# Rescheduling of the attention loop's Strassen input sums, the output projection's remainder order and the final RMSNorm result across the Vector, Scalar and GpSimd engines

A Trainium2 kernel in raw Bass, reviewed for correctness before it was run.

## The reference

~~~python
import jax, jax.numpy as jnp
from jax import lax
import numpy as np
D_MODEL = 1024
BATCH = 1
SEQ = 512
DEPTH = 2
N_MIXERS = 2
N_CONV_LAYERS = (DEPTH + 1) // 2
N_ATTN_LAYERS = DEPTH // 2
CONV_WIDTH = 3
N_HEADS = 16
HEAD_DIM = D_MODEL // N_HEADS
GRID_W = 64
WIN_H_MAX = 8
WIN_W = 16
D_FF = 4 * D_MODEL
NORM_EPS = 1e-6
kernel_name = "hybrid_shortconv_natten2d_encoder"
def rmsnorm(x, g):
    xf = x.astype(jnp.float32)
    y = xf * lax.rsqrt(jnp.mean(xf * xf, axis=-1, keepdims=True) + NORM_EPS)
    return (y * g.astype(jnp.float32)).astype(x.dtype)
def short_conv_mixer(h, w_in, conv_w, w_out):
    u = h @ w_in
    gate_b, gate_c, v = jnp.split(u, 3, axis=-1)
    z = gate_c * v
    zp = jnp.pad(z, ((0, 0), (1, 1), (0, 0)))
    zc = conv_w[0] * zp[:, :-2] + conv_w[1] * zp[:, 1:-1] + conv_w[2] * zp[:, 2:]
    return (gate_b * zc) @ w_out
def neighborhood_attention_2d(h, w_qkv, rpb, w_o):
    bsz, seq, d = h.shape
    rows = seq // GRID_W
    kh = min(WIN_H_MAX, rows)
    qkv = (h @ w_qkv).reshape(bsz, rows, GRID_W, 3, N_HEADS, HEAD_DIM)
    q = qkv[:, :, :, 0] * (HEAD_DIM ** -0.5)
    k = qkv[:, :, :, 1]
    v = qkv[:, :, :, 2]
    cols = jnp.arange(GRID_W)
    row_start = jnp.clip(jnp.arange(rows) - kh // 2, 0, rows - kh)
    col_start = jnp.clip(cols - WIN_W // 2, 0, GRID_W - WIN_W)
    col_idx = col_start[:, None] + jnp.arange(WIN_W)[None, :]
    col_off = col_idx - cols[:, None] + (WIN_W - 1)
    rpb_cols = rpb[:, :, col_off]
    def row_block(args):
        q_row, r = args
        s = row_start[r]
        k_rows = lax.dynamic_slice_in_dim(k, s, kh, axis=1)
        v_rows = lax.dynamic_slice_in_dim(v, s, kh, axis=1)
        k_nb = k_rows[:, :, col_idx]
        v_nb = v_rows[:, :, col_idx]
        scores = jnp.einsum('bqhd,brqchd->bhqrc', q_row, k_nb).astype(jnp.float32)
        row_off = s + jnp.arange(kh) - r + (WIN_H_MAX - 1)
        bias = jnp.transpose(rpb_cols[:, row_off], (0, 2, 1, 3))
        scores = scores + bias[None].astype(jnp.float32)
        p = jax.nn.softmax(scores.reshape(bsz, N_HEADS, GRID_W, kh * WIN_W), axis=-1)
        p = p.reshape(bsz, N_HEADS, GRID_W, kh, WIN_W).astype(v.dtype)
        return jnp.einsum('bhqrc,brqchd->bqhd', p, v_nb)
    out = lax.map(row_block, (jnp.transpose(q, (1, 0, 2, 3, 4)), jnp.arange(rows)))
    out = jnp.transpose(out, (1, 0, 2, 3, 4)).reshape(bsz, seq, d)
    return out @ w_o
def sqrelu_mlp(h, w_up, w_down):
    a = jax.nn.relu(h @ w_up)
    return (a * a) @ w_down
def setup_inputs(seed: int = 0) -> dict:
    key = jax.random.key(seed)
    ks = jax.random.split(key, 16)
    d = D_MODEL
    f32 = jnp.float32
    nrm = lambda k, shp, s: jax.random.normal(k, shp, f32) * s
    return {
        "x": nrm(ks[0], (BATCH, SEQ, d), 1.0),
        "norm_mix": 1.0 + nrm(ks[1], (DEPTH, d), 0.05),
        "conv_w_in": nrm(ks[2], (N_CONV_LAYERS, d, 3 * d), d ** -0.5),
        "conv_w": nrm(ks[3], (N_CONV_LAYERS, CONV_WIDTH, d), CONV_WIDTH ** -0.5),
        "conv_w_out": nrm(ks[4], (N_CONV_LAYERS, d, d), d ** -0.5),
        "attn_w_qkv": nrm(ks[5], (N_ATTN_LAYERS, d, 3 * d), d ** -0.5),
        "attn_rpb": nrm(ks[6], (N_ATTN_LAYERS, N_HEADS, 2 * WIN_H_MAX - 1, 2 * WIN_W - 1), 0.5),
        "attn_w_o": nrm(ks[7], (N_ATTN_LAYERS, d, d), d ** -0.5),
        "norm_mlp": 1.0 + nrm(ks[8], (DEPTH, d), 0.05),
        "mlp_w_up": nrm(ks[9], (DEPTH, d, D_FF), d ** -0.5),
        "mlp_w_down": nrm(ks[10], (DEPTH, D_FF, d), D_FF ** -0.5),
        "norm_final": 1.0 + nrm(ks[11], (d,), 0.05),
    }
def reference(x, norm_mix, conv_w_in, conv_w, conv_w_out, attn_w_qkv, attn_rpb,
              attn_w_o, norm_mlp, mlp_w_up, mlp_w_down, norm_final):
    for i in range(DEPTH):
        h = rmsnorm(x, norm_mix[i])
        j = i // N_MIXERS
        if i % N_MIXERS == 0:
            x = x + short_conv_mixer(h, conv_w_in[j], conv_w[j], conv_w_out[j])
        else:
            x = x + neighborhood_attention_2d(h, attn_w_qkv[j], attn_rpb[j], attn_w_o[j])
        h = rmsnorm(x, norm_mlp[i])
        x = x + sqrelu_mlp(h, mlp_w_up[i], mlp_w_down[i])
    return rmsnorm(x, norm_final)
_drawn_inputs = setup_inputs
def setup_inputs(seed=0):
    import zlib
    import numpy as np
    out = dict(_drawn_inputs(seed))
    spreads = {}
    factors = {}
    for name, (base, spread) in spreads.items():
        noise = np.random.default_rng([zlib.crc32(name.encode()), seed]).standard_normal(out[name].shape)
        drawn = base * np.exp(spread * noise) if base else spread * noise
        out[name] = __import__('jax').numpy.asarray(drawn.astype(out[name].dtype))
    for name, factor in factors.items():
        out[name] = (out[name] * factor).astype(out[name].dtype)
    return out
~~~

## The kernel before

This version passed the check below.

Parts that the change does not touch are left out, as marked.

~~~python
import concourse.bass as bass
from concourse import mybir
from contextlib import ExitStack
P = 128
D = 1024
SEQ = 512
KT = D // P
HEADS = 16
HD = D // HEADS
ROWS, GW, WIN = 8, 64, 16
CHUNKS = 4
EPS = 1e-6
MLP_UNITS = 22 + 28 * (CHUNKS - 1)
W_CV = 0
W_B = 16
W_OUT = 24
W_MLP0 = 38
W_V = W_MLP0 + MLP_UNITS
W_QK = W_V + 8
W_WO = W_QK + 16
W_MLP1 = W_WO + 14
W_END = W_MLP1 + MLP_UNITS
SLOTS = 4
X_SLOTS = 4
NORMAL = ("P1", "P2", "P6", "P5", "P7", "P3", "P4")
LAST = ("P1", "P2", "P5", "P6", "P3", "P7", "P4")
INNER = ("P1", "P5", "P6", "P2", "P7", "P3", "P4")
INNER_LAST = ("P1", "P5", "P6", "P2", "P3", "P7", "P4")
WO_ORDER = ("P1", "P7", "P4", "P6", "P5", "P2", "P3")
WO_PART = {"P1": "Y11", "P7": "T3", "P4": "T4", "P6": "T2", "P5": "T1", "P2": "Y21", "P3": "Y22"}
WO_BANK = {"P1": (0, 2), "P6": (0, 2), "P7": (3, 1), "P4": (3, 1), "P5": (7, 4), "P3": (7, 4), "P2": (5, 6)}
N_SECOND = 1 + 2 * CHUNKS
ENDS = (0, CHUNKS, 2 * CHUNKS)
STARTS = (0, 1, CHUNKS + 1)
BY_UNIT = (0, 1, CHUNKS + 1)
FIRST_BANK = {"P1": 0, "P6": 0, "P7": 0, "P4": 0, "P5": 2, "P3": 2, "P2": 4}
UP_BANK = {"P1": 6, "P6": 6, "P7": 6, "P4": 6, "P5": 2, "P3": 2, "P2": 0}
X_SLOT_OF = {"P1": 0, "P2": 1, "P6": 2, "P5": 3}
TARGET = {"P1": (0, 0), "P2": (0, 0), "P6": (0, 1), "P5": (1, 1), "P7": (1, 1), "P3": (0, 1), "P4": (1, 0)}
# ... lines 40 to 50 left out
MATRIX = [(W_OUT, LAST, False)]
# ... lines 52 to 56 left out
N_MATRIX = len(MATRIX)
SEQ_ATTN = 8
Y_ROLES = ("Y11", "Y12", "Y21", "Y22")
LOAD_ORDER = ("Y12", "Y11", "Y22", "Y21")
LAST_USE = {"Y12": "P5", "T2": "P6", "Y11": "P7", "Y22": "P3", "Y21": "P4"}
# ... lines 62 to 78 left out
ROOMS = rooms_of()
def part_end(s, name):
    return MATRIX[s][0] + 2 * MATRIX[s][1].index(name) + 2
KEYS = [(0, 24), (8, 31), (24, 31), (40, 24)]
HALVES = [(0, 1), (3, 2)]
CHUNKS_OF = [[(ROWS * c0, P), (ROWS * c0 + P, ROWS * nk - P)] for c0, nk in KEYS]
PROB_W = max(2 * ROWS * (KEYS[a][1] + KEYS[b][1]) for a, b in HALVES)
BIAS_W = ROWS * (24 + 31 + 24)
MASKED = -1e30
# ... lines 88 to 102 left out
UNIT_OF_RING = [w for w in range(W_END) if ring_of(w) is not None]
# ... lines 104 to 111 left out
ADDS_WO = 16 + 12 * CHUNKS + 4
SQ_PER = (6, 6, 6, 6)
def adds_after(tc, name):
    order = order_of(tc)
    done = order[:order.index(name) + 1]
# ... lines 117 to 124 left out
def encoder(nc, x, x_tok, wave, weights, blocks, wo, small, gains, rpb, out):
    f32, f32r = mybir.dt.float32, mybir.dt.float32r
    ALU, ACT = mybir.AluOpType, mybir.ActivationFunctionType
    ctx = ExitStack()
    with ctx:
        def sb(name, shape, dt=f32):
            return ctx.enter_context(nc.sbuf_tensor(name, shape, dt))
        def sem(name):
            return ctx.enter_context(nc.semaphore(name))
# ... lines 134 to 136 left out
        with nc.sbuf_tensor("raw", [P, 6 * D], f32) as raw_all:
# ... lines 138 to 163 left out
        X_BLOCK = {"X11": hraw[:, 0:4, 0:256], "X12": hraw[:, 4:8, 0:256], "X21": hraw[:, 0:4, 256:512],
# ... lines 165 to 171 left out
        IN_A = {"P1": (0, 256), "P2": (4, 256), "P4": (4, 0), "P3": (0, 0)}
        IN_ORDER = ("P5", "P7", "P6", "P3")
# ... lines 174 to 190 left out
        V_AT = [(v_tile[0], v_tile[1]), (v_shift[0], v_shift[1]), (v_shift[1], v_shift[2]),
# ... lines 192 to 196 left out
        BIAS_AT = [0, 8 * 24, 8 * 24, 8 * 55]
# ... lines 198 to 218 left out
        banks = ctx.enter_context(nc.psum_tensor("bank", [P, 4096], f32))
# ... lines 220 to 229 left out
        V_BANKS = [(4, 5, 6, 7), (0, 1, 2, 3)]
# ... lines 231 to 243 left out
        rows_dram = nc.dram_tensor("bias_rows", [HEADS, ROWS, 31, ROWS], f32, kind="Internal").ap()
        bias_dram = nc.dram_tensor("bias_tiles", [P, HEADS, BIAS_W], f32, kind="Internal").ap()
        wo_sums = nc.dram_tensor("wo_sums", [4, P, 2 * D + 16], f32, kind="Internal").ap()[:, :, 0:2 * D]
# ... lines 247 to 375 left out
        def _(sp):
            sp.dma_start(par[:], small).then_inc(par_in, 16)
            for k in range(KT):
                sp.dma_start(xT[:, k, :], x[k]).then_inc(x_in[k], 16)
                if k:
                    sp.dma_start(raw_all[:, 4 * P * k:4 * P * (k + 1)], wave[k]).then_inc(first_in[k], 16)
            def ring_source(r):
                w = UNIT_OF_RING[r]
# ... lines 384 to 388 left out
            def load_ring(first, last):
                for r in range(first, last):
                    sp.wait_ge(w_split, UNIT_OF_RING[r - 4] + 1)
                    if UNIT_OF_RING[r] == W_WO:
                        sp.wait_ge(wo_sum, 16 * 4)
                    sp.dma_start(raw_all[:, D * (r % 4):D * (r % 4 + 1)], ring_source(r)).then_inc(raw_in[r % 4], 16)
                    if r == 16:
                        sp.wait_ge(ssq_added, KT - 1)
                        for t in range(4):
                            sp.dma_start(xs[:, t, :], x_tok[t]).then_inc(xs_in, 16)
            def load_matrix(q, roles=LOAD_ORDER):
                before = {at: role for role, at in ROOMS[q - 1].items()}
                for role in roles:
                    was = before[ROOMS[q][role]]
                    if q == SEQ_ATTN:
                        sp.wait_ge(pv_done, 2 * KT)
                        sp.wait_ge(s_lo["S4"], 2)
                    elif was != "free":
                        sp.wait_ge(w_split, part_end(q - 1, LAST_USE[was]))
                    elif q in (2, SEQ_ATTN + 1):
                        sp.wait_ge(x_lo, 19 * by_unit(1 if q == 2 else CHUNKS + 1) + 16)
                    else:
                        sp.wait_ge(w_split, part_end(q - 2, "P4"))
                    if was == "T2" and q != SEQ_ATTN:
                        sp.wait_ge(t3_in, 16 * q)
                        sp.wait_ge(t4_in, 16 * q)
                    sp.dma_start(room[ROOMS[q][role]], blocks[q, Y_ROLES.index(role)]).then_inc(y_in[role], 16)
            load_ring(4, W_OUT + 4)
            load_matrix(1)
            load_ring(W_OUT + 4, W_OUT + 8)
            for q in range(2, SEQ_ATTN):
                load_matrix(q)
            sp.wait_ge(unit_done, MATRIX[SEQ_ATTN - 1][0])
            ends = [ring_of(W_MLP1) + i for i in (-2, 0, 1, 3, 8)]
            load_ring(W_OUT + 8, ends[0])
            for i, role in enumerate(LOAD_ORDER):
                load_matrix(SEQ_ATTN, (role,))
                load_ring(ends[i], ends[i + 1])
            for q in range(SEQ_ATTN + 1, N_MATRIX):
                load_matrix(q)
            sp.wait_ge(out_act, 1)
            sp.dma_start(out[1], xn[1]).then_inc(stored, 16)
            sp.wait_ge(out_ready, 1)
            sp.dma_start(out[0], xn[0]).then_inc(stored, 16)
            sp.wait_ge(out_act, 2)
            sp.dma_start(out[2][:, 512:D], xn[2][:, 512:D]).then_inc(stored, 16)
            for t in (2, 3):
                sp.wait_ge(out_ready, t)
                sp.dma_start(out[t][:, 0:512], xn[t][:, 0:512]).then_inc(stored, 16)
            sp.wait_ge(stored, 16 * 5)
        @block.gpsimd
        def _(pool):
            def add_sums(q):
                at = ROOMS[q]
                pool.wait_ge(t_sum, 2 * q + 2)
                pool.wait_ge(w_split, part_end(q, "P1"))
                pool.dma_start(room[at["Y11"]], room[at["T2"]], accum_op=ALU.add).then_inc(t3_in, 16)
                pool.wait_ge(w_split, part_end(q, "P2"))
                pool.dma_start(room[at["Y21"]], room[at["T2"]], accum_op=ALU.add).then_inc(t4_in, 16)
            def load_bias(j):
                if j > 1:
                    pool.wait_ge(s_free, 2 * (j - 1))
                pool.dma_start(head_bias[j % 2], bias_dram[:, 2 * j:2 * j + 2, :]).then_inc(bias_in[j % 2], 16)
# ... lines 452 to 466 left out
            for role in LOAD_ORDER:
                pool.dma_start(room[ROOMS[0][role]], blocks[0, Y_ROLES.index(role)]).then_inc(y_first[role], 16)
            pool.dma_start(gb[:], gains).then_inc(gb_in, 16)
            pool.wait_ge(rows_in, 16 * ROWS)
            pool.wait_ge(masked_out, 16 * KT)
# ... lines 472 to 500 left out
                pool.wait_ge(v_got, 4 * (half + 1))
                f = slice(512 * half, 512 * half + 512)
                for s in range(4):
                    if s:
                        pool.dma_start(v_shift[s - 1][HD:P, f], v_tile[s][0:HD, f]).then_inc(v_in, 16)
                    pool.dma_start(v_shift[s][0:HD, f], v_tile[s][HD:P, f]).then_inc(v_in, 16)
            pool.wait_ge(tiles_in, 16 * 3 * WIN)
            pool.wait_ge(tr_done, 16)
            for j in range(KT):
                load_bias(j)
            for q in range(SEQ_ATTN, N_MATRIX):
                add_sums(q)
            last = N_SECOND - 1
            pool.wait_ge(gb_in, 16)
            pool.wait_ge(xb_lo, 7 * by_block(last) + 7)
            for f, name in ((0, "P2"), (1, "P3")):
                at = slice(512 * f, 512 * f + 512)
                for t in range(2):
                    pool.wait_ge(adds, adds_after(last, name) - 1 + t)
                    pool.tensor_tensor(xg[t][:, at], xs[:, t, at], gb[:, at], ALU.mult).then_inc(xg_ready, 1)
            for t in range(2):
                pool.wait_ge(adds, adds_after(last, "P7") - 3 + t)
                pool.tensor_tensor(xw[t], xs[:, 2 + t, 512:D], gb[:, 512:D], ALU.mult).then_inc(xw_ready, 1)
        @block.tensor
        def _(pe):
            def three(dst, sh, sl, mh, ml, start, stop, again=False):
                nc.tensor.matmul(dst, sh, mh, start=start, stop=False, skip_group_check=again)
                nc.tensor.matmul(dst, sh, ml, start=False, stop=False, skip_group_check=again)
                return nc.tensor.matmul(dst, sl, mh, start=False, stop=stop, skip_group_check=again)
            def unit(w, b, half=None, ready=None, ks=range(KT)):
                wh, wl = first_form(wh_all, w), first_form(wl_all, w)
                cols = slice(0, SEQ) if half is None else slice(256 * half, 256 * half + 256)
                pe.wait_ge(w_split, w + 1)
                for k in ks:
                    if ready is not None:
                        pe.wait_ge(a_ready, ready + max(k + 1, 2))
                    last = three(bank[b][:, cols], wh[:, k, :], wl[:, k, :], a_h[:, k, cols], a_l[:, k, cols],
# ... lines 538 to 549 left out
            def second(tc):
                order = order_of(tc)
                for pos, name in enumerate(order):
                    w = second_first(tc) + 2 * pos
                    b = first_bank(tc, name)
                    if name == "P1":
                        pe.wait_ge(adds, adds_before(tc))
                        if tc == 0:
                            pe.wait_ge(h_ready, 6)
# ... lines 559 to 566 left out
                    if name == "P6":
                        pe.wait_ge(adds, adds_after(tc, "P1"))
                    if name == "P7":
                        pe.wait_ge(adds, adds_after(tc, "P6"))
                    if name == "P3":
                        pe.wait_ge(adds, adds_after(tc, "P5"))
                    if name == "P4":
                        pe.wait_ge(adds, adds_after(tc, "P3" if tc in ENDS else "P7"))
                    fresh = (name in ("P1", "P5") or (name == "P2" and tc in STARTS) or
                             (name == "P4" and tc in ENDS))
# ... lines 577 to 605 left out
            def up_seven(n, c):
# ... lines 607 to 609 left out
                for pos, name in enumerate(order):
# ... lines 611 to 615 left out
                    if name == "P2":
                        pe.wait_ge(adds, adds_before(1 + CHUNKS * n + c))
                    if name in IN_ORDER:
                        pe.wait_ge(in_lo, 4 * n + IN_ORDER.index(name) + 1)
# ... lines 620 to 777 left out
            for i in range(4, 8):
                values_unit(W_V + i, range(4), V_BANKS[1], None).then_inc(unit_done, 1)
            pe.wait_ge(v_got, 4)
            unit(W_QK, q_bank(0))
# ... lines 782 to 811 left out
            values(0, j)
            pe.wait_ge(adds, ADDS_WO + 4)
            pe.wait_ge(hh_lo, 7)
            o_blocks("P4", range(3))
            values(1, j)
            pe.wait_ge(hh_lo, 8)
            o_blocks("P4", (3,))
            pe.wait_ge(adds, ADDS_WO + 2)
            pe.wait_ge(s_lo["S2"], 2)
            o_blocks("P6", range(4))
            pe.wait_ge(s_lo["S1"], 2)
            pe.wait_ge(attn_free, 4)
            o_blocks("P5", range(4))
            pe.wait_ge(hh_lo, 9)
            o_blocks("P2", range(4))
            pe.wait_ge(adds, ADDS_WO + 12)
            pe.wait_ge(s_lo["S4"], 2)
            pe.wait_ge(w_split, W_MLP1)
            for k in range(4):
# ... lines 831 to 838 left out
        def _(act):
# ... lines 840 to 851 left out
            def x_sums(tc, k):
                act.wait_ge(s_ready, 4 * by_unit(tc) + k + 1)
                if tc and k == 0:
                    act.wait_ge(unit_done, product_end(tc - 1, 6))
                nc.scalar.activation(x_part(tc, pos_of(tc, "P6"), False)[:, k, :], S2[:, k, :], ACT.Copy).then_inc(x_hi, 1)
                nc.scalar.activation(x_part(tc, pos_of(tc, "P5"), False)[:, k, :], S1[:, k, :], ACT.Copy).then_inc(x_hi, 1)
            def x_rest(tc, pos):
                src = {"P7": hraw[:, 0:4, 256:512], "P3": hraw[:, 4:8, 0:256], "P4": hraw[:, 4:8, 256:512]}[order_of(tc)[pos]]
# ... lines 860 to 867 left out
            def root(n, half):
                act.wait_ge(var_ready, 1 + 2 * (n - 1) + half + 1)
                at = slice(2 * half, 2 * half + 2)
                nc.scalar.activation(nrm[:, 2, at], nrm[:, 1, at], ACT.Sqrt).then_inc(std_ready, 1)
            def normalised(n, t):
                act.wait_ge(rms_ready, 2 * (n - 1) + t // 2 + 1)
                nc.scalar.activation(xn[t], xs[:, t, :], ACT.Copy, scale=nrm[:, 5, t:t + 1]).then_inc(xn_even, 1)
            def last_root(t):
                act.wait_ge(var_ready, 9)
                act.wait_ge(sq_acc, sum(SQ_PER) - 1 + t)
                nc.scalar.activation(nrm[:, 2, 2 + t:3 + t], sqa[:, 3, 0, 2 + t:3 + t], ACT.Sqrt, scale=1.0 / D,
                                     bias=nrm[:, 0, 2 + t:3 + t]).then_inc(std_ready, 1)
            def last_result(t):
                act.wait_ge(xw_ready, t + 1)
                act.wait_ge(rms_ready, 8 + t)
                nc.scalar.activation(xn[2 + t][:, 512:D], xw[t], ACT.Copy, scale=nrm[:, 5, 2 + t:3 + t]).then_inc(out_act, 1)
            def a_round(n, half):
                at = slice(256 * half, 256 * half + 256)
                for k in range(KT):
                    act.wait_ge(tr_done, 8 * (n - 1) + 4 * half + k // 2 + 1)
                    src = bank[norm_banks(n, half)[k // 2]][:, 256 * (k % 2):256 * (k % 2) + 256]
                    nc.scalar.activation(a_h[:, k, at], src, ACT.Copy, scale=gain(n, k)).then_inc(a_hi, 1)
            def x_block(tc, name):
                pos = pos_of(tc, name)
# ... lines 892 to 937 left out
            def negate(i):
                act.wait_ge(wo_in, 16 * (i + 1))
                nc.scalar.activation(negated, negated, ACT.Copy, scale=-1.0).then_inc(wo_neg, 1)
            def second(tc):
                first, n = second_first(tc), {0: 1, CHUNKS: 2, 2 * CHUNKS: 4}.get(tc)
                order = order_of(tc)
                for pos in range(7 if n is None else 5):
# ... lines 945 to 955 left out
                        if pos == pos_of(tc, "P6"):
                            x_rest(tc, 6)
                    elif pos < 3:
                        x_block(tc, order[pos + 3])
                if n is None:
                    return
                act.wait_ge(sqa_zero, 1)
                act.wait_ge(adds, adds_after(tc, "P3"))
                squares(n, 0, None)
                squares(n, 1, None)
                root(n, 0)
                hi(first + 14)
                if n < 4:
                    normalised(n, 0)
                else:
                    act.wait_ge(xg_ready, 4)
                    act.wait_ge(rms_ready, 7)
                    nc.scalar.activation(xn[1], xg[1], ACT.Copy, scale=nrm[:, 5, 1:2]).then_inc(out_act, 1)
                hi(first + 15)
                if n < 4:
                    a_round(n, 0)
                act.wait_ge(adds, adds_after(tc, "P7") - 2)
                squares(n, 2, 1)
                squares(n, 3, 1)
                hi(first + 16)
                for t in range(2):
                    act.wait_ge(adds, adds_after(tc, "P7") + t + 1)
                    squares(n, 2 + t, 0)
                    if n == 4:
                        last_root(t)
                        last_result(t)
                if n == 4:
                    act.wait_ge(out_act, 3)
                    act.dma_start(out[3][:, 512:D], xn[3][:, 512:D]).then_inc(stored_act, 16)
                    act.wait_ge(stored_act, 16)
                    return
                root(n, 1)
                hi(first + 17)
                normalised(n, 2)
                a_round(n, 1)
            def mlp(n):
                tc = 1 + CHUNKS * n
                for m in range(KT):
                    w = up_unit(n, m)
                    act.wait_ge(unit_done, w + 1)
                    nc.scalar.activation(hraw[:, m, :], bank[up_bank(n, m)][:], ACT.Relu).then_inc(relu_done, 1)
                    hi(w + 4)
                    act.wait_ge(relu_done, 8 * n + m + 1)
# ... lines 1004 to 1019 left out
            for k in range(KT):
                act.wait_ge(x_in[k], 16)
                nc.scalar.activation(a_h[:, k, :], xT[:, k, :], ACT.Copy, scale=gain(0, k)).then_inc(a_hi, 1)
                if k:
                    act.wait_ge(first_in[k], 16)
# ... lines 1025 to 1055 left out
            def round_q(j):
                act.wait_ge(unit_done, W_QK + 2 * j + 1)
                nc.scalar.activation(q_h, bank[q_bank(j)][:], ACT.Copy, scale=HD ** -0.5).then_inc(qk_hi, 1)
            def round_k(j):
                act.wait_ge(unit_done, W_QK + 2 * j + 2)
                nc.scalar.activation(k_h, bank[k_bank(j)][:], ACT.Copy).then_inc(qk_hi, 1)
            round_q(0)
# ... lines 1063 to 1065 left out
            for j in range(KT):
                def exps(half):
# ... lines 1068 to 1074 left out
                    last.then_inc(exp_done, 1)
                def evacuate(half):
                    act.wait_ge(t_done, 2 * j + (half + 1))
                    nc.scalar.activation(probT[half][:, 0:512], tposed[0][:], ACT.Copy).then_inc(pt_ready, 1)
                def s3_round(k):
                    act.wait_ge(s3_ready, k + 1)
                    nc.scalar.activation(h_h[:, k, 0:256], s3_room[:, k, :], ACT.Copy).then_inc(s3_hi, 1)
                def s_round(name, ks):
                    nc.scalar.activation(s_part(name, False)[:, ks, :], s_raw[name][:, ks, :], ACT.Copy).then_inc(s_hi[name], 1)
                exps(0)
                exps(1)
                if j == KT - 1:
                    break
                act.wait_ge(s_done, 2 * j + 2)
                round_q(j + 1)
                hi(W_QK + 2 * j + 6)
                if 0 < j < 5:
                    s3_round(j - 1)
                evacuate(0)
                round_k(j + 1)
                evacuate(1)
                hi(W_QK + 2 * j + 7)
                act.wait_ge(pv_done, 2 * j + 2)
                if j < 4:
                    nc.scalar.activation(h_raw[:, j, :], attn_out[:], ACT.Copy).then_inc(raw_h, 1)
                    nc.scalar.activation(h_h[:, j, 256:512], attn_out[:, 256:512], ACT.Copy).then_inc(hh_hi, 1)
                else:
                    nc.scalar.activation(h_h[:, j, :], attn_out[:], ACT.Copy).then_inc(hh_hi, 1)
            hi(W_WO + 4)
            act.wait_ge(attn_free, 3)
            act.wait_ge(unit_done, W_WO)
            s_round("S2", slice(0, 3))
            evacuate(0)
            hi(W_WO + 5)
# ... lines 1109 to 1123 left out
            for w in range(W_WO + 9, W_WO + 14):
                hi(w)
            act.wait_ge(adds, ADDS_WO + 12)
            squares(3, 0, None)
            squares(3, 1, None)
# ... lines 1129 to 1132 left out
            a_round(3, 0)
            act.wait_ge(adds, ADDS_WO + 16)
            squares(3, 2, 0)
            squares(3, 3, 0)
            hi(W_WO + 16)
            for t in range(2):
                act.wait_ge(adds, ADDS_WO + 17 + t)
                squares(3, 2 + t, 1)
            root(3, 1)
# ... lines 1142 to 1146 left out
        def _(dve):
# ... lines 1148 to 1170 left out
            def sums_of_x(tc, m):
# ... lines 1172 to 1174 left out
                steps[0] = steps[0] + 1
                nc.vector.tensor_tensor(S1[:, k, :], hraw[:, k, right], hraw[:, m, right], ALU.add).then_inc(chain, 1)
                x_first(tc, m)
                dve.wait_ge(chain, steps[0])
                steps[0] = steps[0] + 1
                nc.vector.tensor_tensor(S2[:, k, :], hraw[:, k, left], S1[:, k, :], ALU.subtract).then_inc(chain, 1)
                nc.vector.tensor_tensor(hraw[:, k, right], hraw[:, k, right], hraw[:, k, left], ALU.subtract)
                dve.wait_ge(chain, steps[0])
                nc.vector.tensor_tensor(hraw[:, m, left], hraw[:, m, left], S2[:, k, :], ALU.add).then_inc(s_ready, 1)
            def x_rest(tc, pos):
                src = {"P7": hraw[:, 0:4, 256:512], "P3": hraw[:, 4:8, 0:256], "P4": hraw[:, 4:8, 256:512]}[order_of(tc)[pos]]
# ... lines 1186 to 1278 left out
            def add(index, t, f, b):
                if index > 1:
                    dve.wait_ge(adds, index - 1)
                cols = slice(512 * f, 512 * f + 512)
                nc.vector.tensor_tensor(xs[:, t, cols], bank[b][:], xs[:, t, cols], ALU.add).then_inc(adds, 1)
            def evict(tc, pos):
                name = order_of(tc)[pos]
# ... lines 1286 to 1290 left out
                if tc not in ENDS:
                    before = adds_after(tc, name) - 2
                    if before > 0:
                        dve.wait_ge(adds, before)
                    dst = xs[:, 2 * half:2 * half + 2, 512 * f:512 * f + 512]
                    src = banks[:, 512 * b:512 * b + 1024].rearrange("p (t n) -> p t n", t=2)
                    nc.vector.tensor_tensor(dst, src, dst, ALU.add).then_inc(adds, 2)
                    return
                both = name == "P7"
# ... lines 1300 to 1304 left out
            def variance(n, half):
# ... lines 1306 to 1311 left out
                link(nc.vector.tensor_tensor(nrm[:, 0, at], sqa[:, n - 1, 0, at], sqa[:, n - 1, 1, at], ALU.add))
                nc.vector.tensor_scalar(nrm[:, 1, at], nrm[:, 0, at], 1.0 / D, EPS, ALU.mult, ALU.add).then_inc(var_ready, 1)
            def last_variance(t):
                dve.wait_ge(var_ready, 9)
                dve.wait_ge(sq_acc, sum(SQ_PER) - 1 + t)
                at = slice(2 + t, 3 + t)
                link(nc.vector.scalar_tensor_tensor(out=nrm[:, 1, at], in0=sqa[:, 3, 0, at], scalar=1.0 / D,
                                                    in1=nrm[:, 0, at], op0=ALU.mult, op1=ALU.add))
            def inverse_rms(n, half, at=None):
                at = at or slice(2 * half, 2 * half + 2)
                dve.wait_ge(std_ready, 1 + 2 * (n - 1) + half + 1)
# ... lines 1323 to 1326 left out
                nc.vector.scalar_tensor_tensor(out=nrm[:, 5, at], in0=nrm[:, 4, at], scalar=1.5, in1=nrm[:, 3, at],
                                               op0=ALU.add, op1=ALU.mult).then_inc(rms_ready, 1)
                dve.wait_ge(rms_ready, 2 * (n - 1) + half + 1)
            def normalised(n, t):
                nc.vector.tensor_scalar(xn[t], xs[:, t, :], nrm[:, 5, t:t + 1], None, ALU.mult).then_inc(xn_odd, 1)
            def result(t, f=slice(0, D)):
                dve.wait_ge(gb_in, 16)
                nc.vector.scalar_tensor_tensor(out=xn[t][:, f], in0=xs[:, t, f], scalar=nrm[:, 5, t:t + 1], in1=gb[:, f],
                                               op0=ALU.mult, op1=ALU.mult).then_inc(out_ready, 1)
            def a_rest(n, half):
                at = slice(256 * half, 256 * half + 256)
# ... lines 1338 to 1343 left out
            def second(tc):
# ... lines 1345 to 1371 left out
                if n is None:
                    return
                at = adds_after(tc, "P7")
                if n == 4:
                    lo(first + 13)
                variance(n, 0)
                if n < 4:
                    lo(first + 13)
                inverse_rms(n, 0)
                if n == 4:
                    evict(tc, 5)
                    dve.wait_ge(tile_done, 4)
                    add(at, 2, 0, 2)
                    dve.wait_ge(sq_acc, sum(SQ_PER) - 2)
                    nc.vector.tensor_scalar(nrm[:, 0, 2:4], sqa[:, 3, 1, 2:4], 1.0 / D, EPS, ALU.mult, ALU.add).then_inc(var_ready, 1)
                    dve.wait_ge(xg_ready, 3)
                    nc.vector.tensor_scalar(xn[0], xg[0], nrm[:, 5, 0:1], None, ALU.mult).then_inc(out_ready, 1)
                    last_variance(0)
                    inverse_rms(n, 1, slice(2, 3))
                    dve.wait_ge(unit_done, first + 14)
                    add(at + 1, 3, 0, 3)
                    result(2, slice(0, 512))
                    last_variance(1)
                    inverse_rms(n, 2, slice(3, 4))
                    result(3, slice(0, 512))
                    return
                normalised(n, 1)
                lo(first + 14)
                evict(tc, 5)
                a_rest(n, 0)
                lo(first + 15)
                dve.wait_ge(tile_done, n)
# ... lines 1404 to 1433 left out
            def scaled(w, b, dst):
                dve.wait_ge(unit_done, w + 1)
                nc.vector.tensor_tensor(dst, bank[b][:], rstd, ALU.mult).then_inc(taken, 1)
            dve.wait_ge(par_in, 16)
            def add_square(k):
# ... lines 1439 to 1464 left out
            dve.wait_ge(ssq_done, 1)
            nc.vector.tensor_scalar(tok[:, 0, :], sums, 1.0 / D, EPS, ALU.mult, ALU.add).then_inc(var_ready, 1)
            dve.wait_ge(std_ready, 1)
            link(nc.vector.reciprocal(tok[:, 2, :], tok[:, 1, :]))
# ... lines 1469 to 1506 left out
            for m in range(KT):
                w = W_B + m
                dve.wait_ge(unit_done, w + 1)
                nc.vector.tensor_tensor(hraw[:, m, :], bank[w % 4][:], hraw[:, m, :], ALU.mult).then_inc(h_ready, 1)
                lo(w + 3)
                if 0 < m < 3:
# ... lines 1513 to 1522 left out
            for i in range(8):
# ... lines 1524 to 1527 left out
                if i:
                    lo(W_V + i + 3)
            def soft_scores(half, j):
                done = 2 * j + (half + 1)
                dve.wait_ge(s_done, done)
# ... lines 1533 to 1544 left out
                nc.vector.tensor_scalar(stat[:, half, 1, :], stat[:, half, 0, :], -1.0, None,
                                        ALU.mult).then_inc(neg_ready, 1)
            def normalise(half, j):
                done = 2 * j + (half + 1)
                dve.wait_ge(exp_done, done)
# ... lines 1550 to 1556 left out
                last.then_inc(p_ready, 1)
            def evacuate(half, j):
                dve.wait_ge(t_done, 2 * j + (half + 1))
                nc.vector.tensor_copy(probT[half][:, 512:1024], tposed[1][:]).then_inc(pt_ready_o, 1)
            def take_q(j):
                dve.wait_ge(qk_hi, 2 * j + 1)
                nc.vector.scalar_tensor_tensor(out=q_l, in0=bank[q_bank(j)][:], scalar=HD ** -0.5, in1=q_h.bitcast(f32),
                                               op0=ALU.mult, op1=ALU.subtract).then_inc(taken, 1)
            def take_k(j):
                dve.wait_ge(qk_hi, 2 * j + 2)
                nc.vector.tensor_tensor(k_l, bank[k_bank(j)][:], k_h.bitcast(f32), ALU.subtract).then_inc(taken, 1)
# ... lines 1568 to 1577 left out
            def s2_sum(k):
                return nc.vector.tensor_tensor(s_raw["S2"][:, k, :], s_raw["S2"][:, k, :], s_raw["S1"][:, k, :], ALU.subtract)
            def s4_sum(k):
                dve.wait_ge(s3_lo, 4)
                src = attn_last if k == 3 else attn_out
                nc.vector.tensor_tensor(s_raw["S4"][:, k, :], src[:, 256:512], s_raw["S2"][:, k, :],
                                        ALU.add).then_inc(attn_free, 1)
            def s_rest(name, ks):
                dve.wait_ge(s_hi[name], 1 if ks.start == 0 else 2)
                nc.vector.tensor_tensor(s_part(name, True)[:, ks, :], s_raw[name][:, ks, :],
                                        s_part(name, False)[:, ks, :].bitcast(f32), ALU.subtract).then_inc(s_lo[name], 1)
            def s3_rest(k):
                dve.wait_ge(s3_hi, k + 1)
                nc.vector.tensor_tensor(h_l[:, k, 0:256], s3_room[:, k, :], h_h[:, k, 0:256].bitcast(f32),
                                        ALU.subtract).then_inc(s3_lo, 1)
            for j in range(KT - 1):
                soft_scores(0, j)
                soft_scores(1, j)
                normalise(0, j)
                lo(W_QK + 2 * j + 5)
                evacuate(0, j)
                normalise(1, j)
                take_q(j + 1)
                lo(W_QK + 2 * j + 6)
                if 0 < j < 5:
                    s3_rest(j - 1)
                evacuate(1, j)
                take_k(j + 1)
                if j < 4:
                    dve.wait_ge(raw_h, j + 1)
                    nc.vector.tensor_tensor(s3_room[:, j, :], h_raw[:, j, 0:256], h_raw[:, j, 256:512],
                                            ALU.subtract).then_inc(s3_ready, 1)
                    dve.wait_ge(hh_hi, j + 1)
                    nc.vector.tensor_tensor(h_l[:, j, 256:512], h_raw[:, j, 256:512], h_h[:, j, 256:512].bitcast(f32),
                                            ALU.subtract).then_inc(hh_lo, 1)
                else:
                    h_rest(j, slice(0, 512))
                    s1_sum(j - 4)
                    link(s2_sum(j - 4))
                    s4_sum(j - 4)
            j = KT - 1
            soft_scores(0, j)
            soft_scores(1, j)
            normalise(0, j)
            lo(W_WO + 3)
            normalise(1, j)
            evacuate(0, j)
            dve.wait_ge(unit_done, W_WO + 2)
            for t in range(2):
                add(ADDS_WO + 1 + t, 2 + t, 0, WO_BANK["P1"][t])
            lo(W_WO + 4)
            s_rest("S2", slice(0, 3))
            lo(W_WO + 5)
            dve.wait_ge(unit_done, W_WO + 4)
            for t in range(2):
                add(ADDS_WO + 3 + t, t, 1, WO_BANK["P7"][t])
            evacuate(1, j)
            dve.wait_ge(hh_hi, KT)
            s1_sum(3)
            s2_sum(3).then_inc(s2_last, 1)
            h_rest(j, slice(0, 256))
            lo(W_WO + 6)
            lo(W_WO + 7)
            s_rest("S2", slice(3, 4))
            s_rest("S1", slice(0, 3))
            s_rest("S1", slice(3, 4))
            h_rest(j, slice(256, 512), attn_last)
            dve.wait_ge(s2_last, 1)
            s4_sum(3)
            s_rest("S4", slice(0, 3))
            s_rest("S4", slice(3, 4))
            lo(W_WO + 8)
            dve.wait_ge(unit_done, W_WO + 6)
            for t in range(2):
                add(ADDS_WO + 5 + t, t, 0, WO_BANK["P4"][t])
            lo(W_WO + 9)
            dve.wait_ge(unit_done, W_WO + 8)
            for t in range(2):
                add(ADDS_WO + 7 + t, t, 1, WO_BANK["P6"][t])
            for t in range(2):
                add(ADDS_WO + 9 + t, t, 0, WO_BANK["P6"][t])
            lo(W_WO + 10)
            lo(W_WO + 11)
            dve.wait_ge(unit_done, W_WO + 10)
            for t in range(2):
                add(ADDS_WO + 11 + t, t, 1, WO_BANK["P5"][t])
            for t in range(2):
                add(ADDS_WO + 13 + t, 2 + t, 1, WO_BANK["P6"][t])
            lo(W_WO + 12)
            lo(W_WO + 13)
            variance(3, 0)
# ... lines 1669 to 1687 left out
def kernel(x, norm_mix, conv_w_in, conv_w, conv_w_out, attn_w_qkv, attn_rpb, attn_w_o, norm_mlp,
# ... lines 1689 to 1731 left out
    args = [nc.dram_tensor(name, a.shape, mybir.dt.from_np(a.dtype), kind="ExternalInput").ap()
            for name, a in arrays.items()]
    out = nc.dram_tensor("out", (4, P, D), mybir.dt.float32, kind="ExternalOutput").ap()
# ... lines 1735 to 1738 left out
~~~

## The change

The change rebalances work between engines in two places. In the attention loop the Vector engine forms the input sums for the output projection one head pair later, behind the first evacuation of the next pair, so that it does not stall on the Scalar engine's copies; the S3 rounding and remainder move back by one trip to match. In the last normalisation the Scalar engine takes over the first token tile's final scaling from the Vector engine, with GpSimd's products and the store waits reordered accordingly. Around the output projection, the remainders are reordered to follow the sequence in which the tensor engine needs them.

~~~diff
--- before.py
+++ after.py
@@ -427,14 +427,14 @@
             for q in range(SEQ_ATTN + 1, N_MATRIX):
                 load_matrix(q)
             sp.wait_ge(out_act, 1)
             sp.dma_start(out[1], xn[1]).then_inc(stored, 16)
-            sp.wait_ge(out_ready, 1)
+            sp.wait_ge(out_act, 2)
             sp.dma_start(out[0], xn[0]).then_inc(stored, 16)
-            sp.wait_ge(out_act, 2)
+            sp.wait_ge(out_act, 3)
             sp.dma_start(out[2][:, 512:D], xn[2][:, 512:D]).then_inc(stored, 16)
             for t in (2, 3):
-                sp.wait_ge(out_ready, t)
+                sp.wait_ge(out_ready, t - 1)
                 sp.dma_start(out[t][:, 0:512], xn[t][:, 0:512]).then_inc(stored, 16)
             sp.wait_ge(stored, 16 * 5)
         @block.gpsimd
         def _(pool):
@@ -512,13 +512,15 @@
                 add_sums(q)
             last = N_SECOND - 1
             pool.wait_ge(gb_in, 16)
             pool.wait_ge(xb_lo, 7 * by_block(last) + 7)
-            for f, name in ((0, "P2"), (1, "P3")):
-                at = slice(512 * f, 512 * f + 512)
-                for t in range(2):
-                    pool.wait_ge(adds, adds_after(last, name) - 1 + t)
-                    pool.tensor_tensor(xg[t][:, at], xs[:, t, at], gb[:, at], ALU.mult).then_inc(xg_ready, 1)
+            for t in range(2):
+                pool.wait_ge(adds, adds_after(last, "P2") - 1 + t)
+                pool.tensor_tensor(xg[t][:, 0:512], xs[:, t, 0:512], gb[:, 0:512], ALU.mult).then_inc(xg_ready, 1)
+            pool.wait_ge(adds, adds_after(last, "P3"))
+            pool.wait_ge(rms_ready, 7)
+            for t in (1, 0):
+                pool.tensor_tensor(xg[t][:, 512:D], xs[:, t, 512:D], gb[:, 512:D], ALU.mult).then_inc(xg_ready, 1)
             for t in range(2):
                 pool.wait_ge(adds, adds_after(last, "P7") - 3 + t)
                 pool.tensor_tensor(xw[t], xs[:, 2 + t, 512:D], gb[:, 512:D], ALU.mult).then_inc(xw_ready, 1)
         @block.tensor
@@ -967,9 +969,9 @@
                 hi(first + 14)
                 if n < 4:
                     normalised(n, 0)
                 else:
-                    act.wait_ge(xg_ready, 4)
+                    act.wait_ge(xg_ready, 3)
                     act.wait_ge(rms_ready, 7)
                     nc.scalar.activation(xn[1], xg[1], ACT.Copy, scale=nrm[:, 5, 1:2]).then_inc(out_act, 1)
                 hi(first + 15)
                 if n < 4:
@@ -982,11 +984,14 @@
                     act.wait_ge(adds, adds_after(tc, "P7") + t + 1)
                     squares(n, 2 + t, 0)
                     if n == 4:
                         last_root(t)
+                        if t == 0:
+                            act.wait_ge(xg_ready, 4)
+                            nc.scalar.activation(xn[0], xg[0], ACT.Copy, scale=nrm[:, 5, 0:1]).then_inc(out_act, 1)
                         last_result(t)
                 if n == 4:
-                    act.wait_ge(out_act, 3)
+                    act.wait_ge(out_act, 4)
                     act.dma_start(out[3][:, 512:D], xn[3][:, 512:D]).then_inc(stored_act, 16)
                     act.wait_ge(stored_act, 16)
                     return
                 root(n, 1)
@@ -1087,10 +1092,10 @@
                     break
                 act.wait_ge(s_done, 2 * j + 2)
                 round_q(j + 1)
                 hi(W_QK + 2 * j + 6)
-                if 0 < j < 5:
-                    s3_round(j - 1)
+                if 1 < j < 6:
+                    s3_round(j - 2)
                 evacuate(0)
                 round_k(j + 1)
                 evacuate(1)
                 hi(W_QK + 2 * j + 7)
@@ -1383,10 +1388,8 @@
                     dve.wait_ge(tile_done, 4)
                     add(at, 2, 0, 2)
                     dve.wait_ge(sq_acc, sum(SQ_PER) - 2)
                     nc.vector.tensor_scalar(nrm[:, 0, 2:4], sqa[:, 3, 1, 2:4], 1.0 / D, EPS, ALU.mult, ALU.add).then_inc(var_ready, 1)
-                    dve.wait_ge(xg_ready, 3)
-                    nc.vector.tensor_scalar(xn[0], xg[0], nrm[:, 5, 0:1], None, ALU.mult).then_inc(out_ready, 1)
                     last_variance(0)
                     inverse_rms(n, 1, slice(2, 3))
                     dve.wait_ge(unit_done, first + 14)
                     add(at + 1, 3, 0, 3)
@@ -1589,21 +1592,9 @@
             def s3_rest(k):
                 dve.wait_ge(s3_hi, k + 1)
                 nc.vector.tensor_tensor(h_l[:, k, 0:256], s3_room[:, k, :], h_h[:, k, 0:256].bitcast(f32),
                                         ALU.subtract).then_inc(s3_lo, 1)
-            for j in range(KT - 1):
-                soft_scores(0, j)
-                soft_scores(1, j)
-                normalise(0, j)
-                lo(W_QK + 2 * j + 5)
-                evacuate(0, j)
-                normalise(1, j)
-                take_q(j + 1)
-                lo(W_QK + 2 * j + 6)
-                if 0 < j < 5:
-                    s3_rest(j - 1)
-                evacuate(1, j)
-                take_k(j + 1)
+            def input_sums(j):
                 if j < 4:
                     dve.wait_ge(raw_h, j + 1)
                     nc.vector.tensor_tensor(s3_room[:, j, :], h_raw[:, j, 0:256], h_raw[:, j, 256:512],
                                             ALU.subtract).then_inc(s3_ready, 1)
@@ -1614,43 +1605,59 @@
                     h_rest(j, slice(0, 512))
                     s1_sum(j - 4)
                     link(s2_sum(j - 4))
                     s4_sum(j - 4)
+            for j in range(KT - 1):
+                soft_scores(0, j)
+                soft_scores(1, j)
+                normalise(0, j)
+                lo(W_QK + 2 * j + 5)
+                evacuate(0, j)
+                if j:
+                    input_sums(j - 1)
+                normalise(1, j)
+                take_q(j + 1)
+                lo(W_QK + 2 * j + 6)
+                if 1 < j < 6:
+                    s3_rest(j - 2)
+                evacuate(1, j)
+                take_k(j + 1)
             j = KT - 1
             soft_scores(0, j)
             soft_scores(1, j)
             normalise(0, j)
+            input_sums(j - 1)
             lo(W_WO + 3)
             normalise(1, j)
             evacuate(0, j)
             dve.wait_ge(unit_done, W_WO + 2)
             for t in range(2):
                 add(ADDS_WO + 1 + t, 2 + t, 0, WO_BANK["P1"][t])
             lo(W_WO + 4)
-            s_rest("S2", slice(0, 3))
-            lo(W_WO + 5)
             dve.wait_ge(unit_done, W_WO + 4)
             for t in range(2):
                 add(ADDS_WO + 3 + t, t, 1, WO_BANK["P7"][t])
             evacuate(1, j)
+            lo(W_WO + 5)
+            s_rest("S2", slice(0, 3))
             dve.wait_ge(hh_hi, KT)
             s1_sum(3)
             s2_sum(3).then_inc(s2_last, 1)
             h_rest(j, slice(0, 256))
             lo(W_WO + 6)
+            s_rest("S2", slice(3, 4))
             lo(W_WO + 7)
-            s_rest("S2", slice(3, 4))
-            s_rest("S1", slice(0, 3))
-            s_rest("S1", slice(3, 4))
             h_rest(j, slice(256, 512), attn_last)
             dve.wait_ge(s2_last, 1)
             s4_sum(3)
-            s_rest("S4", slice(0, 3))
-            s_rest("S4", slice(3, 4))
+            s_rest("S1", slice(0, 3))
+            s_rest("S1", slice(3, 4))
             lo(W_WO + 8)
             dve.wait_ge(unit_done, W_WO + 6)
             for t in range(2):
                 add(ADDS_WO + 5 + t, t, 0, WO_BANK["P4"][t])
+            s_rest("S4", slice(0, 3))
+            s_rest("S4", slice(3, 4))
             lo(W_WO + 9)
             dve.wait_ge(unit_done, W_WO + 8)
             for t in range(2):
                 add(ADDS_WO + 7 + t, t, 1, WO_BANK["P6"][t])
~~~

## The check

The check is the build for the chip, then a run in the instruction-level simulator with its race detector on. The run must end, and the outputs must be finite and agree with the reference within bounds. The ways it can end:

A. it passes
B. a data race: two accesses to the same memory (SBUF, PSUM or DRAM) that nothing orders, a PSUM bank conflict among them
C. a semaphore race: a wait that different increments can meet, or an increment or clear that is not ordered with a wait and can change what the wait sees
D. deadlock or hang: instructions wait on each other for ever, whether the build finds the cycle, the simulator stops, or the run times out
E. NaN or inf turns up in an output or on the way
F. wrong values: finite, but they differ from the reference by more than the check allows
G. a read of memory that was never written or still holds another tile's data, or an access out of bounds
H. the build refuses the kernel: no space, an operand or instruction that the hardware rules do not allow, or a check of the builder such as low-precision accumulation
I. the chip stops the program with an error

## The review, before the run

**Final stage, out_act and out_ready.** ACT now increments `out_act` for xn[1], xn[0], then `last_result(0)` and `last_result(1)`, four in all. SP waits for 1, 2 and 3, and ACT waits for 4 before its own store. `out_ready` now comes only from `result(2)` and `result(3)`, and `sp.wait_ge(out_ready, t - 1)` asks for 1 and 2. SP still issues five stores, which matches `16 * 5`. Safe.

**xg.** GpSimd's order is xg0 low half, xg1 low half, xg1 high half, xg0 high half. `xg_ready` 3 therefore means xg[1] is whole, and 4 means xg[0] is whole. ACT waits for 3 and then 4. Safe.

**GpSimd's new `rms_ready` 7.** It needs `inverse_rms(4, 0)`, which needs ACT's squares and root. Neither of those waits for the high halves of xg, so there is no cycle. `nrm[:, 5, 0:1]` is not rewritten by the later calls, which take slices 2:3 and 3:4. Safe.

**Removed DVE wait on `xg_ready`.** It guarded only the xn[0] product, which has moved. `result` keeps its own `gb_in` wait.

**ACT against DVE on s3_room.** ACT runs `s3_round(j - 2)` for j = 2..5 and waits for `s3_ready` j - 1. DVE supplies that from `input_sums(j - 2)` in trip j - 1. `s3_room` and `h_raw` are indexed by k, so the delay overwrites no slice. Safe.

**raw_h and hh_hi.** `input_sums(j - 1)` needs ACT's copies from the end of its trip j - 1. ACT makes them before `exps(0)` of trip j, and DVE has already passed `exp_done` for that half. Safe.

**attn_out.** For pairs 4 to 6 DVE reads the PSUM result one trip later. PE's wait before reusing that bank is not shown, but `attn_free` is the natural guard. DVE reaches its release without needing PE to write the next values.

**s3_lo, the least trusted place.** `s4_sum` is unchanged and begins with `dve.wait_ge(s3_lo, 4)`. The only increment of `s3_lo` in view is in `s3_rest`, also on DVE, once per k.

- Before the change, `s3_rest(j - 1)` ran for j = 1..4. In trip 4, `s3_rest(3)` raised `s3_lo` to 4. The sums at the end of that same trip then called `s4_sum(0)`, and the wait was met.
- After the change, `if 1 < j < 6: s3_rest(j - 2)` gives k = 0, 1, 2, 3 in trips 2, 3, 4, 5.
- Trip 5 reaches `input_sums(j - 1)`, that is `input_sums(4)`, right after `evacuate(0, j)`. Since 4 is not below 4, it takes the else branch: `h_rest`, `s1_sum`, `link(s2_sum)`, then `s4_sum(0)`.
- At that point `s3_lo` is 3. The fourth increment belongs to `s3_rest(3)`, which stands later in the same trip, after `normalise(1, j)`, `take_q` and `lo`.

DVE executes its own stream in order, so it waits for an increment that lies behind the wait. No other engine is shown raising `s3_lo`. The left-out `h_rest` is accounted for by `hh_lo`: four increments from pairs 0–3, three from pairs 4–6 and two from pair 7 give the 7, 8 and 9 that PE waits for.

Once DVE stops, `normalise(1, 5)` never raises `p_ready`. PE never gets the second half's probabilities, ACT never sees the later `t_done` or `pv_done`, and the stores are never reached.

**Tail of the output projection.** The reordered `s_rest` calls for S2, S1 and S4 keep their own `s_hi` waits. `s4_sum(3)` still follows the `s2_last` wait and precedes the S4 remainders. The run does not get that far.

No new shape, dtype or operand appears that the build would refuse, and the numerics are unchanged. A race reported earlier, in trips 1 to 4, is the main alternative.

Chances: A 3%, B 3%, C 1%, D 91%, E 0.5%, F 0.5%, G 0.5%, H 0.5%, I 0%.

Forecast: D

## The result

The version deadlocked.

~~~text
DeadlockException: Deadlock detected!
simulate(): machine quiescent with 17 timeline(s) still parked — deadlock:
  core 0 I-10614: parked on SemWait { wait: SyncWait { sync_type: semaphore, id: 211, ant_name: Some("s3_lo"), wait_mode: sem_ge_imm, wait_value: Some(4), wait_reg: None }, receive_overhead_ns: 7 }
  core 0 I-10616: parked on DeviceAcquire { device: Engine { engine: DVE, component: WAIT_STAGE }, role: OTHER, parts: DeviceParts { mask: 65535, mode: 0 } }
  core 0 I-10618: parked on DeviceAcquire { device: Engine { engine: DVE, component: WAIT_STAGE }, role: OTHER, parts: DeviceParts { mask: 65535, mode: 0 } }
  core 0 I-10619: parked on DeviceAcquire { device: Engine { engine: DVE, component: WAIT_STAGE }, role: OTHER, parts: DeviceParts { mask: 65535, mode: 0 } }
  core 0 I-10620: parked on DeviceAcquire { device: Engine { engine: DVE, component: WAIT_STAGE }, role: OTHER, parts: DeviceParts { mask: 65535, mode: 0 } }
  core 0 I-10621: parked on DeviceAcquire { device: Engine { engine: DVE, component: WAIT_STAGE }, role: OTHER, parts: DeviceParts { mask: 65535, mode: 0 } }
  core 0 I-10623: parked on DeviceAcquire { device: Engine { engine: DVE, component: WAIT_STAGE }, role: OTHER, parts: DeviceParts { mask: 65535, mode: 0 } }
  core 0 I-10625: parked on DeviceAcquire { device: Engine { engine: DVE, component: WAIT_STAGE }, role: OTHER, parts: DeviceParts { mask: 65535, mode: 0 } }
  core 0 I-10627: parked on DeviceAcquire { device: Engine { engine: DVE, component: WAIT_STAGE }, role: OTHER, parts: DeviceParts { mask: 65535, mode: 0 } }
  core 0 I-258: parked on SemWait { wait: SyncWait { sync_type: semaphore, id: 150, ant_name: Some("w_split"), wait_mode: sem_ge_imm, wait_value: Some(169), wait_reg: None }, receive_overhead_ns: 0 }
  core 0 I-4742: parked on SemWait { wait: SyncWait { sync_type: semaphore, id: 200, ant_name: Some("p_ready"), wait_mode: sem_ge_imm, wait_value: Some(12), wait_reg: None }, receive_overhead_ns: 12 }
  core 0 I-551: parked on SemWait { wait: SyncWait { sync_type: semaphore, id: 168, ant_name: Some("t_sum"), wait_mode: sem_ge_imm, wait_value: Some(18), wait_reg: None }, receive_overhead_ns: 8 }
  core 0 I-8525: parked on SemWait { wait: SyncWait { sync_type: semaphore, id: 201, ant_name: Some("t_done"), wait_mode: sem_ge_imm, wait_value: Some(12), wait_reg: None }, receive_overhead_ns: 8 }
  core 0 I-8527: parked on DeviceAcquire { device: Engine { engine: Activation, component: WAIT_STAGE }, role: OTHER, parts: DeviceParts { mask: 65535, mo
~~~

## The repair

A later version passed the same check. Against the failing version:

~~~diff
--- before.py
+++ after.py
@@ -1575,19 +1575,19 @@
             def h_rest(j, at, src=attn_out):
                 dve.wait_ge(hh_hi, j + 1 + at.start // 256)
                 nc.vector.tensor_tensor(h_l[:, j, at], src[:, at], h_h[:, j, at].bitcast(f32),
                                         ALU.subtract).then_inc(hh_lo, 1)
             def s1_sum(k):
                 link(nc.vector.tensor_tensor(s_raw["S1"][:, k, :], attn_out[:, 0:256], s_raw["S1"][:, k, :], ALU.add))
             def s2_sum(k):
                 return nc.vector.tensor_tensor(s_raw["S2"][:, k, :], s_raw["S2"][:, k, :], s_raw["S1"][:, k, :], ALU.subtract)
             def s4_sum(k):
-                dve.wait_ge(s3_lo, 4)
+                dve.wait_ge(s3_lo, k + 1)
                 src = attn_last if k == 3 else attn_out
                 nc.vector.tensor_tensor(s_raw["S4"][:, k, :], src[:, 256:512], s_raw["S2"][:, k, :],
                                         ALU.add).then_inc(attn_free, 1)
             def s_rest(name, ks):
                 dve.wait_ge(s_hi[name], 1 if ks.start == 0 else 2)
                 nc.vector.tensor_tensor(s_part(name, True)[:, ks, :], s_raw[name][:, ks, :],
                                         s_part(name, False)[:, ks, :].bitcast(f32), ALU.subtract).then_inc(s_lo[name], 1)
             def s3_rest(k):
                 dve.wait_ge(s3_hi, k + 1)
~~~

## Why

**The fault.** A wait on DVE stands ahead of the only increment that can satisfy it. `s4_sum` begins with `dve.wait_ge(s3_lo, 4)`. The increments come from `s3_rest`, also on DVE, one for each k.

**Before the change.** `if 0 < j < 5: s3_rest(j - 1)` ran k = 0 to 3 in trips 1 to 4. The input sums stood at the end of the trip. In trip 4, `s3_rest(3)` raised `s3_lo` to 4, and `s4_sum(0)` came after it.

**After the change.** `if 1 < j < 6: s3_rest(j - 2)` runs k = 0 to 3 in trips 2 to 5. The sums became `input_sums(j - 1)` and moved up to just after `evacuate(0, j)`. The first trip that takes the else branch is trip 5, with `input_sums(4)`. The DVE order in trip 5 is:

1. `evacuate(0, 5)`
2. `input_sums(4)`, which calls `h_rest`, `s1_sum(0)`, `link(s2_sum(0))` and `s4_sum(0)`. The last waits for `s3_lo` 4 while the count is 3.
3. `normalise(1, 5)`, which raises `p_ready`
4. `take_q(6)` and `lo`
5. `s3_rest(3)`, the fourth increment

The waiter is step 2 and the holder is step 5 of the same in-order stream. Both moves were one trip late, but the sums also went ahead of `s3_rest` within the trip, and the constant 4 did not allow for that.

**The message.** I-10614 is parked on `s3_lo` with value 4. The instructions parked on the DVE `WAIT_STAGE` are queued behind it.

The other waits agree with trip 5:

- `p_ready` 12 equals 2·5 + 2, so the missing increment is `normalise(1, 5)`, step 3.
- `t_done` 12 is ACT's `evacuate(1)` with j = 5. ACT's `s3_round(3)` precedes that in its trip 5, so ACT had already issued it and was not what held `s3_rest(3)` back.
- `t_sum` 18 is 2·8 + 2, GpSimd's `add_sums(SEQ_ATTN)`.
- `w_split` 169 is `W_WO + 1`, since `W_WO` works out to 168. It fits SP's `load_ring`.

The `lo` of step 4 is `lo(W_QK + 16)`, that is `lo(168)`, so the `w_split` count fits trip 5 too. The `t_sum` wait lies further downstream.

**The repair.** One line changes: `dve.wait_ge(s3_lo, 4)` becomes `dve.wait_ge(s3_lo, k + 1)`.

| Call | Count of `s3_lo` by code order | Needed |
|---|---|---|
| `s4_sum(0)`, trip 5 | 3 | 1 |
| `s4_sum(1)`, trip 6 | 4 | 2 |
| `s4_sum(2)`, `input_sums(6)` after the loop | 4 | 3 |
| `s4_sum(3)`, tail | 4 | 4 |

Every increment needed now stands earlier in the DVE stream than its wait. This cures the deadlock and keeps an ordering. `s3_rest` runs in ascending k, so k + 1 still means that the remainder of slice k is done, and `s3_rest(k)` itself waits for ACT's rounding through `s3_hi`. The repaired version passed with the race detector on, so the weaker wait left no reported race.

All other edits stayed in the passing version: the final scaling on ACT, GpSimd's order, the store waits, and the reordered `s_rest` and `lo` calls. None of them caused the failure.

**Not settled.** The placement of `s_raw["S4"]` and `s3_room` is in lines left out. That slice k of one reuses slice k of the other is a likely reason for the wait, but it is not shown. Restoring `s3_rest` ahead of `input_sums` within the trip would also break the self-wait; not run.

## On a chip

The chip would hang too: the PSUM page of the Trainium skill describes the VectorE queue as strict FIFO, so an instruction waiting on an increment from a later one never proceeds. The hang-debugging page lists an unsatisfiable set of semaphore waits among the kernel-level causes, and such a run would end in the execution timeout. This was not run on a chip.

## The review in hindsight

The review was right in both letter and cause. The deciding step was to number `s3_rest` against the sums trip by trip: "At that point `s3_lo` is 3. The fourth increment belongs to `s3_rest(3)`, which stands later in the same trip". It then ruled out another source, "No other engine is shown raising `s3_lo`", and accounted for the left-out `h_rest` through the totals 7, 8 and 9 on `hh_lo`. The repair's context later showed that `h_rest` does raise `hh_lo`.

Its prediction that `normalise(1, 5)` would never raise `p_ready` matches the parked wait for 12, and its remark on `t_done` matches the wait for 12 on ACT.

The `attn_out` paragraph rested on a guess about PE's guard, which it marked as not shown. It played no part in the verdict.

## What to carry to other kernels

When a step is moved later by one trip in a software pipeline, recount every wait with a constant threshold at its first use, and include the position within the trip as well as the trip number. An engine that waits on a semaphore that only it raises needs the increment earlier in its own stream, or it stops for good. A threshold that asks for all slices ties the consumer to the last producer; one that asks for k + 1 ties it to the producer of slice k, if the increments come in order of k. Before weakening a wait that way, check that order, that slice k is all that is needed, and that its increment still comes ahead of the wait. In a deadlock report, the counts on the other parked waits can be turned back into a trip number to confirm where the first engine stopped.
